# Attention A: the first key pair's PSUM evacuation split between ScalarE and VectorE, and the per-trip order on three engines rearranged

A Trainium2 kernel in raw Bass, reviewed for correctness before it was run.

## The reference

~~~python
import math
import jax, jax.numpy as jnp
from jax import lax
import numpy as np
D_MODEL = 1024
BATCH = 1
SEQ = 512
DEPTH = 2
DEC_BATCH = 8
DEC_SEQ = 16
PAST_LEN = 512
CHUNK = 64
Q_BLOCK = 128
N_A_LAYERS = max(1, DEPTH // 2)
N_B_LAYERS = DEPTH - N_A_LAYERS
HD_A = 64
H_A = D_MODEL // (2 * HD_A)
QA = H_A * 2 * HD_A
HD_B = 64
H_B = D_MODEL // HD_B
QB = H_B * HD_B
ROT_DIM = HD_A // 4
ROPE_THETA = 500000.0
D_FF = 2816
RMS_EPS = 1e-6
FORGET_BIAS_INIT = 2.0
kernel_name = 'yoco_diff_fox_macaron_stream_step'
def rms_norm(x, g):
    xf = x.astype(jnp.float32)
    y = xf * lax.rsqrt(jnp.mean(xf * xf, axis=-1, keepdims=True) + RMS_EPS)
    return (y * g.astype(jnp.float32)).astype(x.dtype)
def swiglu(x, w_gate, w_up, w_down):
    return (jax.nn.silu(x @ w_gate) * (x @ w_up)) @ w_down
def partial_rope(x, pos):
    half = ROT_DIM // 2
    inv_freq = jnp.power(ROPE_THETA, -jnp.arange(half, dtype=jnp.float32) * 2.0 / ROT_DIM)
    ang = pos[:, None] * inv_freq[None, :]
    shape = (pos.shape[0],) + (1,) * (x.ndim - 3) + (half,)
    cos = jnp.cos(ang).reshape(shape).astype(x.dtype)
    sin = jnp.sin(ang).reshape(shape).astype(x.dtype)
    x1 = x[..., :half]
    x2 = x[..., half:ROT_DIM]
    return jnp.concatenate([x1 * cos - x2 * sin, x2 * cos + x1 * sin, x[..., ROT_DIM:]], axis=-1)
def to_blocks(a):
    b, t = a.shape[:2]
    a = a.reshape((b, t // Q_BLOCK, Q_BLOCK) + a.shape[2:])
    return jnp.moveaxis(a, 1, 0)
def from_blocks(a):
    a = jnp.moveaxis(a, 0, 1)
    return a.reshape((a.shape[0], a.shape[1] * a.shape[2]) + a.shape[3:])
def diff_attn_prompt(q, k, v, lam):
    t = q.shape[1]
    scale = HD_A ** -0.5
    key_chunk = jnp.arange(t) // CHUNK
    def block(args):
        qb, bi = args
        qpos = bi * Q_BLOCK + jnp.arange(Q_BLOCK)
        mask = key_chunk[None, :] <= (qpos // CHUNK)[:, None]
        s = jnp.einsum('bqhcd,bkhcd->bhcqk', qb, k, preferred_element_type=jnp.float32) * scale
        p = jax.nn.softmax(jnp.where(mask, s, -jnp.inf), axis=-1)
        pd = p[:, :, 0] - lam * p[:, :, 1]
        return jnp.einsum('bhqk,bkhe->bqhe', pd.astype(v.dtype), v)
    out = lax.map(block, (to_blocks(q), jnp.arange(t // Q_BLOCK)))
    return from_blocks(out)
def diff_attn_sample(q, k_new, v_new, k_past, v_past, lam):
    p_len = k_past.shape[1]
    scale = HD_A ** -0.5
    s = jnp.concatenate([
        jnp.einsum('bqhcd,bkhcd->bhcqk', q, k_past, preferred_element_type=jnp.float32),
        jnp.einsum('bqhcd,bkhcd->bhcqk', q, k_new, preferred_element_type=jnp.float32)], axis=-1) * scale
    p = jax.nn.softmax(s, axis=-1)
    pd = (p[:, :, 0] - lam * p[:, :, 1]).astype(v_new.dtype)
    return (jnp.einsum('bhqk,bkhe->bqhe', pd[..., :p_len], v_past)
            + jnp.einsum('bhqk,bkhe->bqhe', pd[..., p_len:], v_new))
def fox_prompt(q, k, v, logf):
    t = q.shape[1]
    scale = HD_B ** -0.5
    f_cum = jnp.cumsum(logf, axis=1)
    f_key = jnp.transpose(f_cum, (0, 2, 1))
    kpos = jnp.arange(t)
    def block(args):
        qb, fq, bi = args
        qpos = bi * Q_BLOCK + jnp.arange(Q_BLOCK)
        s = jnp.einsum('bqhd,bkhd->bhqk', qb, k, preferred_element_type=jnp.float32) * scale
        s = s + jnp.transpose(fq, (0, 2, 1))[..., None] - f_key[:, :, None, :]
        s = jnp.where(kpos[None, :] <= qpos[:, None], s, -jnp.inf)
        p = jax.nn.softmax(s, axis=-1)
        return jnp.einsum('bhqk,bkhd->bqhd', p.astype(v.dtype), v)
    out = lax.map(block, (to_blocks(q), to_blocks(f_cum), jnp.arange(t // Q_BLOCK)))
    return from_blocks(out)
def fox_sample(q, k_new, v_new, logf_new, k_past, v_past, logf_past):
    p_len = k_past.shape[1]
    t = q.shape[1]
    scale = HD_B ** -0.5
    f_cum = jnp.cumsum(jnp.concatenate([logf_past.astype(jnp.float32), logf_new], axis=1), axis=1)
    f_bht = jnp.transpose(f_cum, (0, 2, 1))
    f_q = f_bht[:, :, p_len:]
    s_past = (jnp.einsum('bqhd,bkhd->bhqk', q, k_past, preferred_element_type=jnp.float32) * scale
              + f_q[..., None] - f_bht[:, :, None, :p_len])
    s_new = (jnp.einsum('bqhd,bkhd->bhqk', q, k_new, preferred_element_type=jnp.float32) * scale
             + f_q[..., None] - f_q[:, :, None, :])
    causal = jnp.tril(jnp.ones((t, t), dtype=bool))
    s_new = jnp.where(causal, s_new, -jnp.inf)
    p = jax.nn.softmax(jnp.concatenate([s_past, s_new], axis=-1), axis=-1).astype(v_new.dtype)
    return (jnp.einsum('bhqk,bkhd->bqhd', p[..., :p_len], v_past)
            + jnp.einsum('bhqk,bkhd->bqhd', p[..., p_len:], v_new))
def trunk(x, past, g_norm, w_ffn_gate, w_ffn_up, w_ffn_down, w_qkv_a, lambda_a, g_sub_a, w_o_a,
          g_kv_b, w_kv_b, w_f_b, b_f_b, w_q_b, w_o_b, g_final):
    b, t, _ = x.shape
    p0 = 0 if past is None else past[0].shape[2]
    pos = jnp.arange(t, dtype=jnp.float32) + p0
    a_k, a_v = [], []
    b_k = b_v = b_logf = None
    for l in range(DEPTH):
        if l == N_A_LAYERS:
            hkv = rms_norm(x, g_kv_b)
            kv = (hkv @ w_kv_b).reshape(b, t, 2, H_B, HD_B)
            b_k, b_v = kv[:, :, 0], kv[:, :, 1]
            b_logf = jax.nn.log_sigmoid((hkv @ w_f_b).astype(jnp.float32) + b_f_b.astype(jnp.float32))
        x = x + 0.5 * swiglu(rms_norm(x, g_norm[l, 0]), w_ffn_gate[l, 0], w_ffn_up[l, 0], w_ffn_down[l, 0])
        h = rms_norm(x, g_norm[l, 1])
        if l < N_A_LAYERS:
            qkv = h @ w_qkv_a[l]
            q = partial_rope(qkv[..., :QA].reshape(b, t, H_A, 2, HD_A), pos)
            k = partial_rope(qkv[..., QA:2 * QA].reshape(b, t, H_A, 2, HD_A), pos)
            v = qkv[..., 2 * QA:].reshape(b, t, H_A, 2 * HD_A)
            lam_init = 0.8 - 0.6 * math.exp(-0.3 * l)
            lq = lambda_a[l].astype(jnp.float32)
            lam = jnp.exp(jnp.sum(lq[0] * lq[1])) - jnp.exp(jnp.sum(lq[2] * lq[3])) + lam_init
            if past is None:
                o = diff_attn_prompt(q, k, v, lam)
            else:
                o = diff_attn_sample(q, k, v, past[0][l], past[1][l], lam)
            o = rms_norm(o, g_sub_a[l]) * (1.0 - lam_init)
            x = x + o.reshape(b, t, QA) @ w_o_a[l]
            a_k.append(k)
            a_v.append(v)
        else:
            j = l - N_A_LAYERS
            q = (h @ w_q_b[j]).reshape(b, t, H_B, HD_B)
            if past is None:
                o = fox_prompt(q, b_k, b_v, b_logf)
            else:
                o = fox_sample(q, b_k, b_v, b_logf, past[2], past[3], past[4])
            x = x + o.reshape(b, t, QB) @ w_o_b[j]
        x = x + 0.5 * swiglu(rms_norm(x, g_norm[l, 2]), w_ffn_gate[l, 1], w_ffn_up[l, 1], w_ffn_down[l, 1])
    y = rms_norm(x, g_final)
    return y, jnp.stack(a_k), jnp.stack(a_v), b_k, b_v, b_logf
def setup_inputs(seed: int = 0) -> dict:
    key = jax.random.key(seed)
    ks = jax.random.split(key, 22)
    D = D_MODEL
    def nrm(k, shape, scale):
        return scale * jax.random.normal(k, shape, dtype=jnp.float32)
    return {
        'x_prompt': nrm(ks[0], (BATCH, SEQ, D), 1.0),
        'x_sample': nrm(ks[1], (DEC_BATCH, DEC_SEQ, D), 1.0),
        'cache_a_k': nrm(ks[2], (N_A_LAYERS, DEC_BATCH, PAST_LEN, H_A, 2, HD_A), 1.0),
        'cache_a_v': nrm(ks[3], (N_A_LAYERS, DEC_BATCH, PAST_LEN, H_A, 2 * HD_A), 1.0),
        'cache_b_k': nrm(ks[4], (DEC_BATCH, PAST_LEN, H_B, HD_B), 1.0),
        'cache_b_v': nrm(ks[5], (DEC_BATCH, PAST_LEN, H_B, HD_B), 1.0),
        'cache_b_logf': jax.nn.log_sigmoid(FORGET_BIAS_INIT + nrm(ks[6], (DEC_BATCH, PAST_LEN, H_B), 1.0)),
        'g_norm': 1.0 + nrm(ks[7], (DEPTH, 3, D), 0.02),
        'w_ffn_gate': nrm(ks[8], (DEPTH, 2, D, D_FF), D ** -0.5),
        'w_ffn_up': nrm(ks[9], (DEPTH, 2, D, D_FF), D ** -0.5),
        'w_ffn_down': nrm(ks[10], (DEPTH, 2, D_FF, D), D_FF ** -0.5),
        'w_qkv_a': nrm(ks[11], (N_A_LAYERS, D, 3 * QA), D ** -0.5),
        'lambda_a': nrm(ks[12], (N_A_LAYERS, 4, HD_A), 0.1),
        'g_sub_a': 1.0 + nrm(ks[13], (N_A_LAYERS, 2 * HD_A), 0.02),
        'w_o_a': nrm(ks[14], (N_A_LAYERS, QA, D), QA ** -0.5),
        'g_kv_b': 1.0 + nrm(ks[15], (D,), 0.02),
        'w_kv_b': nrm(ks[16], (D, 2 * QB), D ** -0.5),
        'w_f_b': nrm(ks[17], (D, H_B), D ** -0.5),
        'b_f_b': FORGET_BIAS_INIT + nrm(ks[18], (H_B,), 0.1),
        'w_q_b': nrm(ks[19], (N_B_LAYERS, D, QB), D ** -0.5),
        'w_o_b': nrm(ks[20], (N_B_LAYERS, QB, D), QB ** -0.5),
        'g_final': 1.0 + nrm(ks[21], (D,), 0.02),
    }
def reference(x_prompt, x_sample, cache_a_k, cache_a_v, cache_b_k, cache_b_v, cache_b_logf,
              g_norm, w_ffn_gate, w_ffn_up, w_ffn_down, w_qkv_a, lambda_a, g_sub_a, w_o_a,
              g_kv_b, w_kv_b, w_f_b, b_f_b, w_q_b, w_o_b, g_final):
    y_prompt, new_a_k_prompt, new_a_v_prompt, new_b_k_prompt, new_b_v_prompt, new_b_logf_prompt = trunk(
        x_prompt, None, g_norm, w_ffn_gate, w_ffn_up, w_ffn_down, w_qkv_a, lambda_a, g_sub_a, w_o_a,
        g_kv_b, w_kv_b, w_f_b, b_f_b, w_q_b, w_o_b, g_final)
    y_sample, new_a_k_sample, new_a_v_sample, new_b_k_sample, new_b_v_sample, new_b_logf_sample = trunk(
        x_sample, (cache_a_k, cache_a_v, cache_b_k, cache_b_v, cache_b_logf),
        g_norm, w_ffn_gate, w_ffn_up, w_ffn_down, w_qkv_a, lambda_a, g_sub_a, w_o_a,
        g_kv_b, w_kv_b, w_f_b, b_f_b, w_q_b, w_o_b, g_final)
    return (y_prompt, y_sample,
            new_a_k_prompt, new_a_v_prompt, new_b_k_prompt, new_b_v_prompt, new_b_logf_prompt,
            new_a_k_sample, new_a_v_sample, new_b_k_sample, new_b_v_sample, new_b_logf_sample)
_drawn_inputs = setup_inputs
def setup_inputs(seed=0):
    import zlib
    import numpy as np
    out = dict(_drawn_inputs(seed))
    spreads = {}
    factors = {'g_sub_a': 4.038,
     'g_kv_b': 7.941,
     'g_final': 20.743,
     'cache_b_logf': 8.188,
     'b_f_b': 3.409}
    for name, (base, spread) in spreads.items():
        noise = np.random.default_rng([zlib.crc32(name.encode()), seed]).standard_normal(out[name].shape)
        drawn = base * np.exp(spread * noise) if base else spread * noise
        out[name] = __import__('jax').numpy.asarray(drawn.astype(out[name].dtype))
    for name, factor in factors.items():
        out[name] = (out[name] * factor).astype(out[name].dtype)
    return out
~~~

## The kernel before

This version passed the check below.

Parts that the change does not touch are left out, as marked.

~~~python
from contextlib import ExitStack, contextmanager
from functools import partial
import concourse.bass as bass
from concourse import mybir
F32 = mybir.dt.float32
F32R = mybir.dt.float32r
BF16 = mybir.dt.bfloat16
ALU = mybir.AluOpType
ACT = mybir.ActivationFunctionType
AX = mybir.AxisListType.X
P = 128
D = 1024
KB = D // P
NP, DB, DS = 512, 8, 16
T = NP + DB * DS
TB = T // P
HT = T // 2
FF = 2816
GROUPS = (2, 3, 3, 3)
PAIRS = FF // (2 * P)
PAST = 512
PB = PAST // P
PAIR = 8
HB = 16
EPS = 1e-6
SCALE = 0.125
NEG = -1e30
LAM_INIT = 0.2
IDENT, CAUSAL, CHUNKED, SPREAD, SAME, OTHER, STEP, QSEL, QTRI = (i * P for i in range(9))
COMP0 = 9 * P
COMP1 = COMP0 + 1
ROPE = COMP0 + 2
NCONST = ROPE + TB * 16
K_SPREAD, K_SAME, K_OTHER, K_STEP = P, 2 * P, 3 * P, 4 * P
K_COMP0 = K_STEP + DS
K_COMP1, K_ROPE = K_COMP0 + 1, K_COMP0 + 2
NKEPT = K_ROPE + TB * 16
M_EYE0, M_CAUSAL0, M_CHUNKED, M_EYE1, M_CAUSAL1, M_OWN, M_QTRI = (i * P for i in range(7))
M_PICK = 7 * P
M_QSEL = M_PICK + DB * 32
NMASK = M_QSEL + 32
QKV_TILES, KV_TILES, SQ_TILES = 24, 16, 8
ROW_TILES = 4
ROLES = ("W11", "S1", "S2", "W12", "S3", "S4", "W22")
ROLE_SLOT = dict(zip(ROLES, ("a", "b", "c", "hi0", "lo0", "hi1", "lo1")))
SUMS = ("S1", "S2", "S3", "S4")
STANDARD = ((("W11", "a"), ("W21", "b"), ("W12", "hi0"), ("W22", "lo0")), (("W11", "c"), ("W12", "lo1"), ("W21", "hi1"), ("W22", "hi0")))
EARLY = (1, 3)
ACT_SQUARES = 3
EARLY_ROLES = ("W11", "S1", "S2")
# ... lines 51 to 129 left out
PLAN = Plan()
UNIT, LOAD = PLAN.unit, PLAN.load
BASE = {name: UNIT[name, 0] for name in ("qkv", "oa", "kv", "wf", "kv_rest", "qb", "ob")}
SLOT = {name: LOAD[name, 0] % 2 for name in BASE}
EARLY_COUNT = {(f, 0, 0, role): 3 * n + m + 1 for n, f in enumerate(EARLY) for m, role in enumerate(EARLY_ROLES)}
# ... lines 135 to 144 left out
X_ORDERS = x_orders()
X_COUNT = [[{x: sum(len(X_ORDERS[e][i]) for e in range(f)) + n + 1 for n, x in enumerate(order)} for i, order in enumerate(X_ORDERS[f])]
           for f in range(4)]
X_SUM, X_HIGH, X_LOW = ([X_COUNT[f][i] for f in range(4)] for i in range(3))
for n, x in enumerate("123"):
    X_LOW[0].update({(x, k): X_LOW[0]["x", k if x == "1" else 4 + k] for k in range(4)})
FORGET = {name: n + 1 for n, name in enumerate(("absz_ready", "LT_read", "logf_done", "lfN_read", "EX_done", "new_read", "LO_ready"))}
STORED = {"ak": 32, "av": 64, "bk": 96, "bf": 160, "bv": 192}
QKV_ORDER = (2, 3, 0, 1, 4, 5)
def at_hooks(first, step, calls):
    return {first + step * i: call for i, call in enumerate(calls)}
LAST_PARTS = (slice(0, 3 * P), slice(3 * P, T))
FINAL = [(0, 0, 0), (1, 0, 1), (0, 1, 2), (1, 1, 3), (0, 2, 6), (1, 2, 4), (0, 3, 7), (1, 3, 0), (0, 4, 1), (1, 4, 2)]
# ... lines 158 to 170 left out
def yoco_stream_step(nc, x_prompt, x_sample, cache_a_k, cache_a_v, cache_b_k, cache_b_v, cache_b_logf,
# ... lines 172 to 175 left out
    with ExitStack() as ctx:
        ctx.enter_context(nc.allow_non_contiguous_dma("gate biases and log-forget rows"))
        def sb(name, shape, dt=F32):
            return ctx.enter_context(nc.sbuf_tensor(name, shape, dt))
        def lent(*specs):
            with ExitStack() as s:
                return [s.enter_context(nc.sbuf_tensor(*spec)) for spec in specs]
        sems = {}
        def sem(name):
            if name not in sems:
                sems[name] = ctx.enter_context(nc.semaphore(name))
# ... lines 187 to 212 left out
        PS = ctx.enter_context(nc.psum_tensor("PS", [P, 8, 512], F32))
# ... lines 214 to 268 left out
        FS = R1[:, 8192:8832], rB[:, :]
# ... lines 270 to 283 left out
        FP = R2[:, 4096:6144].rearrange("p (s c k) -> p s c k", s=2, c=2)
# ... lines 285 to 292 left out
        LN = R1[:, 5120:5632].rearrange("p (k m) -> p k m", k=PB)
        LT = R1[:, 5632:6144]
# ... lines 295 to 299 left out
        EX = R1[:, 8704:8832]
        FC = R1[:, 8832:9360]
        LO = R1[:, 9408:10048]
# ... lines 303 to 324 left out
        GSUB = gT[:, 64:65]
# ... lines 326 to 331 left out
        G_KV, G_FINAL = 6, 7
# ... lines 333 to 343 left out
        def _(sp):
# ... lines 345 to 362 left out
            def load_constants():
                sp.dma_start(cst[:, K_SPREAD:K_COMP0], shape_consts[:, SPREAD:STEP + DS]).then_inc(setup_in, 16)
                sp.dma_start(cst[:, K_COMP0:NKEPT], shape_consts[:, COMP0:NCONST]).then_inc(setup_in, 16)
                for c in range(2):
                    rows = slice(64 * c, 64 * c + 64)
                    sp.dma_start(mask_in[rows, 0:3 * P], shape_consts[0:64, IDENT:IDENT + 3 * P]).then_inc(setup_in, 16)
                    sp.dma_start(mask_in[rows, 3 * P:5 * P], shape_consts[64:P, IDENT:IDENT + 2 * P]).then_inc(setup_in, 16)
                sp.dma_start(mask_in[0:DB, 5 * P:6 * P], new_mask.rearrange("o (b k) -> (o b) k", b=DB)).then_inc(setup_in, 16)
                sp.dma_start(mask_in[:, 6 * P:8 * P], shape_consts[:, QSEL:QSEL + 2 * P]).then_inc(setup_in, 16)
                sp.dma_start(lamN[:, :], lambda_a.rearrange("l c d -> l (c d)").to_broadcast([P, 4 * 64])).then_inc(setup_in, 16)
# ... lines 373 to 501 left out
        def _(pool):
# ... lines 503 to 541 left out
            pool.wait_ge(sem("q_read"), PAIR)
            for b in range(DB):
                stage("B", b)
        @block.tensor
        def _(pe):
# ... lines 547 to 774 left out
            def head_flips(x, w, h):
                n = heads_turned[0]
                heads_turned[0] += 1
                if n >= 2:
                    pe.wait_ge(sem("heads_read"), n - 1)
                for t in range(PB):
                    last = flip(PS[:, 5 + h % 2, t * P:(t + 1) * P], nat[:, w, t, h * P:(h + 1) * P])
                last.then_inc(sem("heads_turned"), 1)
# ... lines 783 to 796 left out
            def first_keys(x, h, bank):
                pe.wait_ge(sem(f"k_in{x}{h // 4}"), 16)
                if h >= 2:
                    pe.wait_ge(sem("first_read" + x), h - 1)
                for k in range(PB):
                    last = flip(PS[:, bank, k * P:(k + 1) * P], Knat[:, h // 4, k, (h % 4) * P:(h % 4 + 1) * P])
                last.then_inc(sem("kt_ready" + x), 1)
            def prompt_scores(x, h, blocks):
                if h == PAIR:
                    return
# ... lines 807 to 811 left out
                    for c in range(2):
                        rows = slice(64 * c, 64 * c + 64)
                        pe.matmul(PS[:, c, at], qh[rows, h, t * P:(t + 1) * P], kT[rows, h, 0:(t + 1) * P], start=True, stop=False)
                    for c in range(2):
                        rows = slice(64 * c, 64 * c + 64)
                        out = PS[:, c, at.stop - P:at.stop]
                        if x == "A":
                            last = pe.matmul(out, mask(M_EYE0, P, rows), mask(M_CHUNKED, P, rows), start=False, stop=True)
                        else:
                            pe.matmul(out, mask(M_EYE0, P, rows), mask(M_CAUSAL0, P, rows), start=False, stop=False)
                            last = pe.matmul(out, mask(M_EYE1, P, rows), mask(M_CAUSAL1, P, rows), start=False, stop=True)
                last.then_inc(sem("s_ready" + x), len(blocks))
            def attend(x):
                parts = range(1 if x == "A" else 2)
                pT, qbd = turned_probs[x], queries[x]
                def key_pair(b, j):
                    if b == DB:
                        return
                    if j % 2 == 0:
                        pe.wait_ge(sem(f"k_in{x}{j // 2}"), b * 16 + 16)
                    if j == 0:
                        pe.wait_ge(sem("sexp_doneA" if x == "A" else "biasedB"), b * 2)
                        if x == "B" and b >= 2:
                            pe.wait_ge(sem("os_readB"), b - 1)
                        if x == "A" and b >= 3:
                            pe.wait_ge(sem("columns_readA"), b - 2)
                    else:
                        pe.wait_ge(sem("pairs_read" + x), (b - 1) * 4 + j)
                    for h in range(2):
                        at = (2 * j + h) % 4 * P
                        for k in range(PB):
                            for r in range(2):
                                to = (4 * h + k) * 64
                                last = half_flip(PS[:, 3 + 4 * r, to:to + 64], Knat[:, j // 2, k, at:at + P], r)
                    last.then_inc(sem("kt_ready" + x), 2)
                def turn(h, t):
                    n = h * 4 + t
                    pe.wait_ge(sem("p_ready" + x), n + 1)
                    if t == 0 and h > 0:
                        pe.wait_ge(sem("o_read" + x), h)
                        pe.wait_ge(sem("os_read" + x), h)
                    if n >= 1:
                        pe.wait_ge(sem("pt_read" + x), n)
# ... lines 855 to 860 left out
                def output_rows(h):
                    if h < 0:
                        return
                    pe.wait_ge(sem("pt_readA"), h * 4 + 4)
                    for t in range(PB):
                        q = slice(t * P, (t + 1) * P)
                        for k in range(t + 1):
                            last = pe.matmul(PS[:, 6, q], pT[:, 0, k, q], vN[:, k, h * P:(h + 1) * P], start=(k == 0), stop=(k == t))
                    last.then_inc(sem("o_readyA"), 1)
                def output_columns(h):
                    if h < 0:
                        return
                    pe.wait_ge(sem("pt_readB"), h * 4 + 4)
                    for k in range(PB):
                        for c in parts:
                            e = slice(64 * c, 64 * c + 64)
                            v = vN[:, k, h * P + e.start:h * P + e.stop]
                            last = pe.matmul(PS[e, output_bank(h), k * P:512], v, pT[:, c, k, k * P:512],
                                             start=(k == 0), stop=(k == PB - 1), skip_group_check=True)
                    last.then_inc(sem("o_readyB"), 1)
                def output_flips(h):
                    if h < 0:
                        return
                    pe.wait_ge(sem("on_scaled"), h + 1)
                    if h >= PAIR - 2:
                        pe.wait_ge(sem("columns_readA"), h)
                    for t in range(PB):
                        last = flip(PS[:, 7, t * P:(t + 1) * P], On[:, t * P:(t + 1) * P])
                    last.then_inc(sem("on_turned"), 1)
                def stream_scores(b):
                    if b >= 1:
                        pe.wait_ge(sem("pairs_read" + x), 4 * b)
                    else:
                        pe.wait_ge(sem("first_read" + x), PAIR)
                    pe.wait_ge(sem("q_staged" + x), 2 * b + 2)
                    if b >= 1:
                        for g in range(2):
                            pe.wait_ge(sem(f"oN_ready{x}{g}"), b)
                    quads = [(j, slice(32 * j, 32 * j + 32)) for j in range(4)]
                    for g in range(2):
                        for j, rows in quads:
                            pe.matmul(PS[rows, 2 + 2 * g, :], qbd[:, 4 * g + j, :], kTc[:, 4 * g + j, :], start=True, stop=True,
                                      tile_position=(0, 32 * j), skip_group_check=True)
                    for g in range(2):
                        for j, rows in quads:
                            pe.matmul(fresh(g)[rows], qbd[:, 4 * g + j, :], kT[:, 4 * g + j, NP:T], start=True, stop=False,
                                      tile_position=(0, 32 * j), skip_group_check=True)
# ... lines 908 to 915 left out
                def stream_turn(b):
                    pe.wait_ge(sem("sexp_done" + x), b * 2 + 2)
                    for g in range(2):
                        for k in range(PB):
                            for r in range(2):
                                at = (4 * g + k) * 64
                                last = half_flip(PS[:, 2 + 2 * r, at:at + 64], (t0, t1)[g][:, key_block(g, k)], r)
                    last.then_inc(sem("pd_ready" + x), 1)
                def stream_turn_new(b):
                    for r in range(2):
                        pe.wait_ge(sem(f"pd_read{x}{r}"), b * 2 + 1)
                    for g in range(2):
                        for r in range(2):
                            last = half_flip(PS[:, 2 + 2 * r, 64 * g:64 * g + 64], (t0, t1)[g][:, key_block(g, PB)], r)
                    last.then_inc(sem("pd_ready" + x), 1)
                def stream_values(b):
# ... lines 932 to 934 left out
                    for g in range(2):
                        for k in range(PB + 1):
                            for j in range(4):
                                e = slice((4 * g + j) * P, (4 * g + j + 1) * P)
                                v = Vc[:, k, e] if k < PB else vN[:, TB - 1, e]
                                last = pe.matmul(PS[32 * j:32 * j + 32, 2 + 2 * g, 0:P], (t2, sqacc)[g][:, k * P + 32 * j:k * P + 32 * j + 32], v,
                                                 start=(k == 0), stop=(k == PB), tile_position=(0, 32 * j), skip_group_check=True)
                        last.then_inc(sem("pv_ready" + x), 1)
                def stream_sums(b):
                    if b < 0:
                        return
# ... lines 946 to 956 left out
                            last = flip(PS[:, 5, g * P:(g + 1) * P], oN[:, g, :])
                    else:
                        pe.wait_ge(sem("pt_readB"), b * 4 + 4)
                        for g in range(2):
                            pe.wait_ge(sem(f"oN_readyB{g}"), b + 1)
                        for g in range(2):
                            for r in range(2):
                                last = half_flip(PS[:, 6 + r, 64 * g:64 * g + 64], oN[:, g, :], r)
                    last.then_inc(sem("os_turned" + x), 1)
                if x == "A":
                    prompt_scores(x, 0, (0, 1))
                    pe.wait_ge(sem("rows_read"), 6 * TB + 2)
                    pe.wait_ge(sem("tail_rows_read"), 1)
                    for i in range(PAIR):
                        stream_scores(i)
                        output_flips(i - 2)
                        stream_sums(i - 1)
                        output_rows(i - 1)
                        stream_flips(i - 1)
                        prompt_scores(x, i, (2,))
                        turn(i, 0)
                        key_pair(i + 1, 0)
                        stream_turn(i)
                        turn(i, 1)
                        key_pair(i + 1, 1)
                        prompt_scores(x, i, (3,))
                        stream_turn_new(i)
                        turn(i, 2)
                        key_pair(i + 1, 2)
                        stream_values(i)
                        key_pair(i + 1, 3)
                        prompt_scores(x, i + 1, (0, 1))
                        turn(i, 3)
                    output_flips(PAIR - 2)
                    stream_sums(PAIR - 1)
                    output_rows(PAIR - 1)
                    stream_flips(PAIR - 1)
                    return partial(output_flips, PAIR - 1)
                else:
                    prompt_scores(x, 0, (2,))
                    for i in range(PAIR):
                        stream_scores(i)
                        output_columns(i - 1)
                        stream_flips(i - 1)
                        prompt_scores(x, i, (3,))
                        turn(i, 0)
                        key_pair(i + 1, 0)
                        stream_turn(i)
                        turn(i, 1)
                        key_pair(i + 1, 1)
                        turn(i, 2)
                        stream_turn_new(i)
                        key_pair(i + 1, 2)
                        prompt_scores(x, i + 1, (0, 1))
                        stream_values(i)
                        key_pair(i + 1, 3)
                        prompt_scores(x, i + 1, (2,))
                        turn(i, 3)
                    stream_flips(PAIR - 1)
                    output_columns(PAIR - 1)
# ... lines 1017 to 1071 left out
            def past_logs():
                pe.wait_ge(sem("logf_in"), 64)
                pe.wait_ge(sem("col_root_ready"), 2)
                for k in range(PB):
                    last = flip(PS[:, 7, k * P:(k + 1) * P], LN[:, k, :])
                last.then_inc(sem("forget_turned"), 1)
# ... lines 1078 to 1095 left out
            def first_scores():
                pe.wait_ge(sem("q_read"), 1)
                prompt_scores("B", 0, (0, 1))
            ffn(2, (rows_done, tails_done), unseeded=(5, 6, 7))
            down("qb", KB, xn_hi, xn_lo, lambda k: (sem("xn_ready"), 2 * KB + k + 1), 3,
# ... lines 1101 to 1128 left out
        def _(act):
# ... lines 1130 to 1339 left out
            def first_keys(x, bank):
                for h in range(PAIR):
                    act.wait_ge(sem("kt_ready" + x), h + 1)
                    act.activation(kTc[:, h, :], PS[:, bank + h % 2, :], ACT.Copy).then_inc(sem("first_read" + x), 1)
            def tail_rows(tile, at):
                for t in range(2, TB):
# ... lines 1346 to 1351 left out
            def attend(x):
                pT, parts = turned_probs[x], 1 if x == "A" else 2
                def exps(h, t):
                    if h == PAIR:
                        return
# ... lines 1357 to 1364 left out
                    last.then_inc(sem("exp_done" + x), 1)
                def turned(h, t):
                    if h < 0:
                        return
                    act.wait_ge(sem("pt_ready" + x), h * 4 + t + 1)
                    if h >= 1:
                        act.wait_ge(sem("o_ready" + x), h)
                    for r in range(2):
                        at = t * P + 64 * r
                        last = act.activation(pT[:, :, 0:t + 1, at:at + 64],
                                              PS[:, 5 + r, 0:parts * (t + 1) * 64].rearrange("p (c k q) -> p c k q", c=parts, q=64),
                                              ACT.Copy)
                    last.then_inc(sem("pt_read" + x), 1)
                def key_pair(b, j):
                    if b == DB:
                        return
                    act.wait_ge(sem("kt_ready" + x), b * 8 + 2 * j + 2)
                    for r in range(2):
                        last = act.activation(kTc[:, 2 * j:2 * j + 2, :].rearrange("p h (k r q) -> p r (h k) q", k=PB, r=2)[:, r],
                                              PS[:, 3 + 4 * r, :].rearrange("p (n q) -> p n q", q=64), ACT.Copy)
                    last.then_inc(sem("pairs_read" + x), 1)
                def stream_exps(b):
                    for g in range(2):
                        act.wait_ge(sem("snb_ready" + x), b * 2 + g + 1)
                        p, s = (t0, t1)[g], st[:, 2 + g, :]
                        act.activation(p, stream(g) if x == "A" else p, ACT.Exp, bias=s[:, 2:3],
                                       scale=SCALE if x == "A" else 1.0,
                                       accum_out=s[:, 4:5]).then_inc(sem("sexp_done" + x), 1)
                def differences(b):
                    act.wait_ge(sem("pd_ready" + x), b * 2 + 1)
                    act.activation(turned_half(0), PS[:, 2, :].rearrange("p (g k q) -> p g k q", g=2, q=64), ACT.Copy).then_inc(
                        sem(f"pd_read{x}0"), 1)
                def new_differences(b):
                    act.wait_ge(sem("pd_ready" + x), b * 2 + 2)
                    act.activation(tt[:, 2:4, PAST:PAST + 64], PS[:, 2, 0:P].rearrange("p (g q) -> p g q", g=2), ACT.Copy).then_inc(
                        sem(f"pd_read{x}0"), 1)
                def result(b):
                    act.wait_ge(sem("pv_ready" + x), b * 2 + 1)
                    if b >= 1:
# ... lines 1404 to 1432 left out
                def high(h):
                    if h == PAIR - 1:
                        act.wait_ge(sem("columns_readA" if x == "A" else "o_readB"), PAIR)
                    else:
                        act.wait_ge(sem("os_read" + x), PAIR)
                    act.activation(act_hi[:, h, :], oT[:, h, :], ACT.Copy).then_inc(sem(f"o{x}_hi"), 1)
                exps(0, 0)
                exps(0, 1)
                if x == "A":
                    for i in range(PAIR):
                        turned(i - 1, 3)
                        if i:
                            exps(i, 0)
                            exps(i, 1)
                        stream_squares(i - 1)
                        stream_roots(i - 1)
                        stream_exps(i)
                        squares(i - 1)
                        turned(i, 0)
                        key_pair(i + 1, 0)
                        exps(i, 2)
                        differences(i)
                        turned(i, 1)
                        roots(i - 1)
                        key_pair(i + 1, 1)
                        new_differences(i)
                        turned(i, 2)
                        exps(i, 3)
                        key_pair(i + 1, 2)
                        result(i)
                        key_pair(i + 1, 3)
                    turned(PAIR - 1, 3)
                    stream_squares(PAIR - 1)
                    stream_roots(PAIR - 1)
                    high(0)
                    high(1)
                    squares(PAIR - 1)
                    high(2)
                    high(3)
                    roots(PAIR - 1)
                    for h in range(4, PAIR - 1):
                        high(h)
                    tile_high("oa", 1)
                    high(PAIR - 1)
                else:
                    for i in range(PAIR):
                        turned(i - 1, 3)
                        exps(i, 2)
                        stream_exps(i)
                        turned(i, 0)
                        key_pair(i + 1, 0)
                        differences(i)
                        turned(i, 1)
                        key_pair(i + 1, 1)
                        turned(i, 2)
                        exps(i, 3)
                        key_pair(i + 1, 2)
                        exps(i + 1, 0)
                        exps(i + 1, 1)
                        key_pair(i + 1, 3)
                    tile_high("ob", 0)
                    turned(PAIR - 1, 3)
                    for h in range(PAIR):
                        high(h)
# ... lines 1497 to 1651 left out
        def _(dve):
# ... lines 1653 to 1937 left out
            def attend(x):
                def score_peaks(h, t):
# ... lines 1940 to 1945 left out
                    return last
                def peaks(h, blocks):
                    if h == PAIR:
                        return
# ... lines 1950 to 1957 left out
                    dve.tensor_scalar(s[:, :, 2:4], s[:, :, 0:2], -SCALE if x == "A" else -1.0, None, ALU.mult).then_inc(
                        sem("nb_ready" + x), len(blocks))
                def combine(h, t):
                    if h == PAIR:
                        return
                    s, p0, p1 = row_stats(t), probs(x, t)[:, 0, :], probs(x, t)[:, 1, :]
                    dve.wait_ge(sem("exp_done" + x), h * 4 + t + 1)
                    if x == "A":
                        own = ost[:, h % 2 * 4 + t:h % 2 * 4 + t + 1]
                        dve.reciprocal(s[:, 5:6], s[:, 5:6]).then_inc(step, 1)
                        dve.wait_ge(step, count.next())
                        dve.scalar_tensor_tensor(out=s[:, 6:7], in0=s[:, 5:6], scalar=neg_lam, in1=own, op0=ALU.mult,
                                                 op1=ALU.mult).then_inc(step, 1)
                        dve.wait_ge(step, count.next())
                        dve.scalar_tensor_tensor(out=p0, in0=p1, scalar=s[:, 6:7], in1=p0, op0=ALU.mult,
                                                 op1=ALU.add).then_inc(sem("p_readyA"), 1)
                    else:
                        dve.reciprocal(s[:, 4:6], s[:, 4:6]).then_inc(step, 1)
                        dve.wait_ge(step, count.next())
                        dve.tensor_scalar(p0, p0, s[:, 4:5], None, ALU.mult)
                        dve.tensor_scalar(p1, p1, s[:, 5:6], None, ALU.mult).then_inc(sem("p_readyB"), 1)
                def stream_peaks(b):
                    dve.wait_ge(sem("ss_ready" + x), b + 1)
                    for g in range(2):
                        s = st[:, 2 + g, :]
                        if x == "A":
                            last = dve.reduce_max(s[:, 0:1], stream(g), AX).then_inc(step, 1)
                            count.next()
                        else:
                            dve.wait_ge(sem("f_inB"), b * 64 + 64)
                            dve.tensor_tensor_reduce(out=(t0, t1)[g], in0=stream(g), in1=forget_at(b, g), scale=SCALE,
                                                     scalar=-3e38, op0=ALU.add, op1=ALU.max,
                                                     accum_out=s[:, 0:1]).then_inc(sem("biasedB"), 1)
                    if x == "A":
                        dve.wait_ge(step, count.off + count.n)
                    else:
                        dve.wait_ge(sem("biasedB"), b * 2 + 2)
# ... lines 1995 to 1998 left out
                def stream_norms(b):
# ... lines 2000 to 2006 left out
                    dve.tensor_scalar(factor, total, comp, None, ALU.mult).then_inc(sem("norm_readyA"), 1)
                def differences(b):
                    dve.wait_ge(sem("pd_ready" + x), b * 2 + 1)
                    dve.tensor_copy(turned_half(1), PS[:, 4, :].rearrange("p (g k q) -> p g k q", g=2, q=64)).then_inc(
                        sem(f"pd_read{x}1"), 1)
                def new_differences(b):
                    dve.wait_ge(sem("pd_ready" + x), b * 2 + 2)
                    for r in range(1 if x == "A" else 0, 2):
                        at = PAST + 64 * r
                        dve.tensor_copy(tt[:, 2:4, at:at + 64], PS[:, 2 + 2 * r, 0:P].rearrange("p (g q) -> p g q", g=2)).then_inc(
                            sem(f"pd_read{x}{r}"), 1)
                def result(b):
                    if b >= 1:
                        dve.wait_ge(sem("os_turned" + x), b)
# ... lines 2021 to 2053 left out
                def sums(h):
# ... lines 2055 to 2059 left out
                    count.next()
                    dve.reduce_sum(ost[:, 8:12], Sq.rearrange("p (t e) -> p t e", t=PB), AX).then_inc(step, 1)
                    dve.wait_ge(step, count.next())
                    dve.tensor_tensor(add, add, ost[:, 8:12], ALU.add).then_inc(sem("on_summed"), 1)
                def scale_rows(h):
                    if h < 0:
                        return
                    dve.wait_ge(sem("on_root"), h + 1)
                    r = ost[:, 12:16].rearrange("p (t o) -> p t o", o=1).to_broadcast([P, PB, P])
                    rows = On.rearrange("p (t e) -> p t e", t=PB)
                    dve.tensor_tensor(rows, rows, r, ALU.mult).then_inc(sem("on_scaled"), 1)
                def output_columns(h):
# ... lines 2072 to 2077 left out
                        dve.wait_ge(sem("o_readyB"), h + 1)
                        dve.tensor_copy(oT[:, h, 0:NP], PS[:, output_bank(h), :]).then_inc(sem("o_readB"), 1)
                def low_part(h):
                    dve.wait_ge(sem(f"o{x}_hi"), h + 1)
                    dve.tensor_tensor(act_lo[:, h, :], oT[:, h, :], act_hi[:, h, :].bitcast(F32), ALU.subtract).then_inc(
                        sem(f"o{x}_split"), 1)
                if x == "B":
                    peaks(0, (0, 1))
                    queries_out(KB - 1)
                dve.memset(queries[x], 0.0).then_inc(sem("qbd_clear" + x), 1)
                if x == "A":
                    peaks(0, (0, 1))
                    for i in range(PAIR):
                        combine(i, 0)
                        stream_peaks(i)
                        output_columns(i - 2)
                        stream_scale(i - 1)
                        combine(i, 1)
                        output_rows(i - 1)
                        stream_output(i - 1)
                        peaks(i, (2,))
                        stream_norms(i)
                        differences(i)
                        sums(i - 1)
                        combine(i, 2)
                        scale_rows(i - 1)
                        peaks(i, (3,))
                        new_differences(i)
                        combine(i, 3)
                        result(i)
                        peaks(i + 1, (0, 1))
                    output_columns(PAIR - 2)
                    stream_scale(PAIR - 1)
                    output_rows(PAIR - 1)
                    stream_output(PAIR - 1)
                    for h in range(3):
                        low_part(h)
                    sums(PAIR - 1)
                    low_part(3)
                    scale_rows(PAIR - 1)
                    for h in range(4, PAIR - 1):
                        low_part(h)
                    dve.wait_ge(w_split, UNIT["oa", 1])
                    tile_low("oa", 1)
                    output_columns(PAIR - 1)
                    low_part(PAIR - 1)
                else:
                    combine(0, 0)
                    for i in range(PAIR):
                        peaks(i, (2,))
                        stream_peaks(i)
                        output_columns(i - 1)
                        stream_output(i - 1)
                        combine(i, 1)
                        combine(i, 2)
                        peaks(i, (3,))
                        differences(i)
                        stream_norms(i)
                        new_differences(i)
                        peaks(i + 1, (0, 1))
                        combine(i, 3)
                        result(i)
                        combine(i + 1, 0)
                    dve.wait_ge(w_split, UNIT["ob", 0])
                    dve.wait_ge(sem("pt_readyB"), PAIR * 4 - 1)
# ... lines 2143 to 2234 left out
            count.next()
            pick = masks[:, M_PICK:M_PICK + DB * 32].rearrange("p (b m) -> p b m", b=DB)
            dve.tensor_copy(pick, ident[:, 0:DB].rearrange("p (b o) -> p b o", o=1).to_broadcast([P, DB, 32])).then_inc(step, 1)
            dve.wait_ge(step, count.next())
            dve.tensor_copy(mask(M_OWN, P, slice(0, DB)), mask_in[0:DB, 5 * P:6 * P]).then_inc(sem("masks_made"), 1)
            for c in range(2):
                dve.tensor_tensor_reduce(out=t0[:, 64 * c:64 * c + 64], in0=lamN[:, 128 * c:128 * c + 64],
# ... lines 2242 to 2298 left out
            dve.wait_ge(sem("forget_step"), FORGET["lfN_read"])
            same = cst[:, K_SAME:K_SAME + P].rearrange("p (b h) -> p b h", b=DB)
            new = lfN[:, TB - 1:TB, :].to_broadcast([P, DB, HB])
            dve.tensor_tensor(EX.rearrange("p (b h) -> p b h", b=DB), same, new, ALU.mult).then_inc(sem("forget_step"), 1)
            dve.wait_ge(sem("forget_turned"), 3)
            dve.tensor_copy(small[:, 16:32], PS[:, 7, 0:DS]).then_inc(sem("forget_step"), 1)
# ... lines 2305 to 2309 left out
            dve.tensor_scalar(LO[:, 0:PAST], FC[:, 0:PAST], -1.0 / SCALE, None, ALU.mult)
            mine = FC[:, PAST:PAST + DS].rearrange("p (o t) -> p o t", o=1).to_broadcast([P, DB, DS])
            dve.tensor_tensor(EX.rearrange("p (b h) -> p b h", b=DB), same, mine, ALU.mult).then_inc(step, 1)
            dve.wait_ge(step, count.next())
            dve.scalar_tensor_tensor(out=LO[:, PAST:T], in0=EX, scalar=-1.0 / SCALE, in1=cst[:, K_OTHER:K_OTHER + P],
# ... lines 2315 to 2364 left out
_INS = ['x_prompt', 'x_sample', 'cache_a_k', 'cache_a_v', 'cache_b_k', 'cache_b_v', 'cache_b_logf', 'g_norm', 'w_ffn_gate',
        'w_ffn_up', 'w_ffn_down', 'w_qkv_a', 'lambda_a', 'g_sub_a', 'w_o_a', 'g_kv_b', 'w_kv_b', 'w_f_b', 'b_f_b', 'w_q_b',
        'w_o_b', 'g_final']
_OUTS = [(1, NP, D), (DB, DS, D), (1, 1, NP, 8, 2, 64), (1, 1, NP, 8, 128), (1, NP, HB, 64), (1, NP, HB, 64), (1, NP, HB),
         (1, DB, DS, 8, 2, 64), (1, DB, DS, 8, 128), (DB, DS, HB, 64), (DB, DS, HB, 64), (DB, DS, HB)]
def shape_constants():
    import numpy as np
# ... lines 2372 to 2385 left out
    for t in range(TB):
# ... lines 2387 to 2389 left out
        c[:, ROPE + 16 * t + 8:ROPE + 16 * t + 16] = np.sin(ang)
    own = np.where(np.arange(P)[None, :] // DS == np.arange(DB)[:, None], 0, NEG).astype(np.float32)
    return c, own.reshape(1, DB * P)
def kernel(**inputs):
# ... lines 2394 to 2400 left out
    for name in [*_INS, *consts]:
        a = _np.ascontiguousarray(inputs[name] if name in inputs else consts[name])
        arrays[f"in_{name}_dram"] = a
        args.append(nc.dram_tensor(f"in_{name}_dram", a.shape, _mybir.dt.from_np(a.dtype), kind="ExternalInput").ap())
    for i, shape in enumerate(_OUTS):
        args.append(nc.dram_tensor(f"out_{i}_dram", shape, F32, kind="ExternalOutput").ap())
    args.append(nc.dram_tensor("f_prompt_scr", (HB, NP), F32, kind="Internal").ap())
    args.append(nc.dram_tensor("f_sample_scr", (P, T), F32, kind="Internal").ap())
# ... lines 2409 to 2412 left out
~~~

## The change

In pass A, the first transposed key pair of each stream after stream 0 leaves PSUM on two engines: ScalarE copies the lower halves from bank 3 and VectorE copies the upper halves from bank 7 in `first_pair_uppers`. `pairs_readA` therefore rises by five per stream instead of four, and the TensorE waits are rescaled through `reads` and `first_pair_reads`. The trip order on TensorE, ScalarE and VectorE is rearranged so that key flips, stream turns and score block 2 start earlier and the row-norm work moves off the critical path. Pass B keeps its old counts and order.

~~~diff
--- before.py
+++ after.py
@@ -823,8 +823,9 @@
                 last.then_inc(sem("s_ready" + x), len(blocks))
             def attend(x):
                 parts = range(1 if x == "A" else 2)
                 pT, qbd = turned_probs[x], queries[x]
+                reads, first_pair_reads = (5, 2) if x == "A" else (4, 1)
                 def key_pair(b, j):
                     if b == DB:
                         return
                     if j % 2 == 0:
@@ -835,9 +836,9 @@
                             pe.wait_ge(sem("os_readB"), b - 1)
                         if x == "A" and b >= 3:
                             pe.wait_ge(sem("columns_readA"), b - 2)
                     else:
-                        pe.wait_ge(sem("pairs_read" + x), (b - 1) * 4 + j)
+                        pe.wait_ge(sem("pairs_read" + x), (b - 1) * reads + first_pair_reads + j - 1)
                     for h in range(2):
                         at = (2 * j + h) % 4 * P
                         for k in range(PB):
                             for r in range(2):
@@ -888,9 +889,9 @@
                         last = flip(PS[:, 7, t * P:(t + 1) * P], On[:, t * P:(t + 1) * P])
                     last.then_inc(sem("on_turned"), 1)
                 def stream_scores(b):
                     if b >= 1:
-                        pe.wait_ge(sem("pairs_read" + x), 4 * b)
+                        pe.wait_ge(sem("pairs_read" + x), reads * b)
                     else:
                         pe.wait_ge(sem("first_read" + x), PAIR)
                     pe.wait_ge(sem("q_staged" + x), 2 * b + 2)
                     if b >= 1:
@@ -968,23 +969,23 @@
                     pe.wait_ge(sem("rows_read"), 6 * TB + 2)
                     pe.wait_ge(sem("tail_rows_read"), 1)
                     for i in range(PAIR):
                         stream_scores(i)
+                        stream_sums(i - 1)
+                        prompt_scores(x, i, (2,))
                         output_flips(i - 2)
-                        stream_sums(i - 1)
                         output_rows(i - 1)
                         stream_flips(i - 1)
-                        prompt_scores(x, i, (2,))
-                        turn(i, 0)
                         key_pair(i + 1, 0)
                         stream_turn(i)
+                        turn(i, 0)
+                        key_pair(i + 1, 1)
+                        stream_turn_new(i)
+                        prompt_scores(x, i, (3,))
                         turn(i, 1)
-                        key_pair(i + 1, 1)
-                        prompt_scores(x, i, (3,))
-                        stream_turn_new(i)
-                        turn(i, 2)
                         key_pair(i + 1, 2)
                         stream_values(i)
+                        turn(i, 2)
                         key_pair(i + 1, 3)
                         prompt_scores(x, i + 1, (0, 1))
                         turn(i, 3)
                     output_flips(PAIR - 2)
@@ -1378,9 +1379,9 @@
                 def key_pair(b, j):
                     if b == DB:
                         return
                     act.wait_ge(sem("kt_ready" + x), b * 8 + 2 * j + 2)
-                    for r in range(2):
+                    for r in range(1 if x == "A" and j == 0 else 2):
                         last = act.activation(kTc[:, 2 * j:2 * j + 2, :].rearrange("p h (k r q) -> p r (h k) q", k=PB, r=2)[:, r],
                                               PS[:, 3 + 4 * r, :].rearrange("p (n q) -> p n q", q=64), ACT.Copy)
                     last.then_inc(sem("pairs_read" + x), 1)
                 def stream_exps(b):
@@ -1446,22 +1447,22 @@
                             exps(i, 1)
                         stream_squares(i - 1)
                         stream_roots(i - 1)
                         stream_exps(i)
+                        exps(i, 2)
+                        key_pair(i + 1, 0)
+                        differences(i)
+                        turned(i, 0)
+                        key_pair(i + 1, 1)
                         squares(i - 1)
-                        turned(i, 0)
-                        key_pair(i + 1, 0)
-                        exps(i, 2)
-                        differences(i)
+                        new_differences(i)
                         turned(i, 1)
+                        key_pair(i + 1, 2)
+                        exps(i, 3)
+                        result(i)
+                        turned(i, 2)
+                        key_pair(i + 1, 3)
                         roots(i - 1)
-                        key_pair(i + 1, 1)
-                        new_differences(i)
-                        turned(i, 2)
-                        exps(i, 3)
-                        key_pair(i + 1, 2)
-                        result(i)
-                        key_pair(i + 1, 3)
                     turned(PAIR - 1, 3)
                     stream_squares(PAIR - 1)
                     stream_roots(PAIR - 1)
                     high(0)
@@ -1975,8 +1976,14 @@
                         dve.reciprocal(s[:, 4:6], s[:, 4:6]).then_inc(step, 1)
                         dve.wait_ge(step, count.next())
                         dve.tensor_scalar(p0, p0, s[:, 4:5], None, ALU.mult)
                         dve.tensor_scalar(p1, p1, s[:, 5:6], None, ALU.mult).then_inc(sem("p_readyB"), 1)
+                def first_pair_uppers(b):
+                    if b == DB:
+                        return
+                    dve.wait_ge(sem("kt_readyA"), b * 8 + 2)
+                    dve.tensor_copy(kTc[:, 0:2, :].rearrange("p h (k r q) -> p r (h k) q", k=PB, r=2)[:, 1],
+                                    PS[:, 7, :].rearrange("p (n q) -> p n q", q=64)).then_inc(sem("pairs_readA"), 1)
                 def stream_peaks(b):
                     dve.wait_ge(sem("ss_ready" + x), b + 1)
                     for g in range(2):
                         s = st[:, 2 + g, :]
@@ -2089,24 +2096,25 @@
                     peaks(0, (0, 1))
                     for i in range(PAIR):
                         combine(i, 0)
                         stream_peaks(i)
+                        peaks(i, (2,))
                         output_columns(i - 2)
                         stream_scale(i - 1)
-                        combine(i, 1)
                         output_rows(i - 1)
                         stream_output(i - 1)
-                        peaks(i, (2,))
+                        first_pair_uppers(i + 1)
+                        differences(i)
+                        combine(i, 1)
                         stream_norms(i)
-                        differences(i)
+                        new_differences(i)
+                        peaks(i, (3,))
+                        combine(i, 2)
                         sums(i - 1)
-                        combine(i, 2)
+                        result(i)
+                        combine(i, 3)
+                        peaks(i + 1, (0, 1))
                         scale_rows(i - 1)
-                        peaks(i, (3,))
-                        new_differences(i)
-                        combine(i, 3)
-                        result(i)
-                        peaks(i + 1, (0, 1))
                     output_columns(PAIR - 2)
                     stream_scale(PAIR - 1)
                     output_rows(PAIR - 1)
                     stream_output(PAIR - 1)
~~~

## The check

The check is the build for the chip, then a run in the instruction-level simulator with its race detector on. The run must end, and the outputs must be finite and agree with the reference within bounds. The ways it can end:

A. it passes
B. a data race: two accesses to the same memory (SBUF, PSUM or DRAM) that nothing orders, a PSUM bank conflict among them
C. a semaphore race: a wait that different increments can meet, or an increment or clear that is not ordered with a wait and can change what the wait sees
D. deadlock or hang: instructions wait on each other for ever, whether the build finds the cycle, the simulator stops, or the run times out
E. NaN or inf turns up in an output or on the way
F. wrong values: finite, but they differ from the reference by more than the check allows
G. a read of memory that was never written or still holds another tile's data, or an access out of bounds
H. the build refuses the kernel: no space, an operand or instruction that the hardware rules do not allow, or a check of the builder such as low-precision accumulation
I. the chip stops the program with an error

## The review, before the run

**`pairs_readA` counts.** Per stream, ScalarE adds 4 (j = 0..3) and VectorE adds 1.
- `key_pair(b, j)` waits for `(b - 1) * 5 + 2 + j - 1`. For b = 1 that is 2, 3, 4, and for b = 2 it is 7, 8, 9.
- `stream_scores(b)` waits for 5b, and `key_pair(b + 1, 0)` follows it on TensorE, so no increments of an older stream are outstanding.
- Value 5i+2 needs both the ScalarE and the VectorE increment, because ScalarE's j = 1 copy needs `kt_readyA` from the flips behind that wait.
- The two increments are unordered with each other, but no wait uses 5i+1, so the sum is unambiguous.
- For B, `reads` = 4 and `first_pair_reads` = 1 give back `(b-1)*4+j` and `4*b`.

The kernel otherwise tends to give each engine its own semaphore (`pd_readA0`/`pd_readA1`, `oN_readyA{g}`). A strict detector might dislike this sharing.

**Bank 7.** `first_pair_uppers(b)` waits for `kt_readyA >= b*8+2`, the same value as ScalarE's j = 0 copy. The next flips into bank 7 wait for both copies. `output_flips(i-2)` follows `stream_scores(i)` and its 5i wait. `key_pair(i+1, 0)` waits for `columns_readA >= i-1`, which `output_columns(i-2)` supplies earlier in the VectorE trip. ScalarE reads bank 3 meanwhile, so there is no bank conflict.

**`kTc`.** The two engines write disjoint 64-column halves, as `turned_half(0)` and `turned_half(1)` already do. The previous readers are earlier TensorE matmuls covered by `kt_readyA`. The next reader waits for 5(i+1). The rearranged shapes are 8 by 64 on both sides.

**Deadlock, one trip.**
- TensorE flips pair 0 after `stream_flips(i-1)`, which needs work VectorE does before `first_pair_uppers`.
- ScalarE reaches its j = 0 copy after `exps(i,2)`, which needs `peaks(i,(2,))`. That now follows `stream_peaks(i)` and needs only score block 2.
- `stream_turn_new(i)` needs both `differences(i)`, and neither sits behind it.
- `scale_rows(i-1)` ends the VectorE trip and needs `roots(i-1)`, the last ScalarE call. That needs `sums(i-1)`, which is earlier on VectorE.
- `output_flips(i-1)` in the next trip then finds `on_scaled`.
- b = 8 returns early on all three engines.

No cycle was found.

**Banks 5 and 6.** `turn(i,0)` still waits for `o_readA` and `os_readA`. `output_rows` still waits for `pt_readA`, and `stream_flips` stays behind it. Banks 2 and 4 keep their explicit `sexp_done` and `pd_read` waits. `stream_sums` now precedes `output_flips`. Its bank is not shown, and bank 7 would be a problem, but bank 5 or 6 fits better.

**Row-norm state.** The `own` columns alternate with h. `sums(i-1)` still precedes `peaks(i+1,(0,1))`, which releases the exps that overwrite that half of `ost`. `On` is protected by `output_columns(i-2)`, which waits for its flips before `output_rows(i-1)` rewrites it. `squares(i-1)` moves behind `turned(i,0)`. That is safe if VectorE's `output_rows` releases `o_readA`, the likely arrangement.

**Least trusted place: `row_stats(t)` and `probs("A", t)`.** `exps(i,2)` now runs before `turned(i,0)`, and `exps(i,3)` before `turned(i,2)`. `peaks(i,(3,))` also precedes `combine(i,2)`. If t = 2 and t = 3 shared a slot, ScalarE's new sum could race with the reciprocal of `s[:, 5:6]`. Pass B already runs block 2's exps before `turned(i,0)`, and `peaks(i+1,(0,1))` before `combine(i,3)`, so its stat slots are more than two. That proves slot 3 distinct from 0 and 1, but not from 2. Four small slots is the natural layout.

**Numerics and build.** The values are the same, copied by another engine. VectorE already copies flipped PSUM data in the same form. The build risk is small.

A 60%, B 16%, C 11%, D 4%, E 1%, F 4%, G 2%, H 1%, I 1%.

Forecast: A

## The result

The version passed the check. It also gave the right result on a Trainium2 chip.

## Which parts matter

Each of these was run through the same check:

- the change without its part at lines 839 to 839 (from `pe.wait_ge(sem("pairs_read" + x), (b - 1) * 4 + j)`) of the kernel before: failed with a semaphore race ("SemaphoreRace: PE (I-5819) waits for semaphore $182 pairs_readA >= 1, which can be met by DVE (I-27541) (incremented it to 1) and also by Activation (I-22144) (incremented it to 2): on hardware the wait may pass after either.")
- the change without its part at lines 892 to 987 (from `pe.wait_ge(sem("pairs_read" + x), 4 * b)`) of the kernel before: failed with a data race ("RaceCondition: Single-core race (core 0) / READ(R1) without proper synchronization with prior op WRITE(R1) which is Activation instruction #430, but this READ is only synchronized with Activation instructions through #429. / Prior Instruction I-22171 : ACT Activation wait:S[kt_readyA]>=16 out=[dt.float32@R1_set+7168:[[14144, 128], [128, 8], [1, 64]]] in=[dt.float32@PS_set+1536:[[4096, 128], [1, 512]], 0, 1, 0] func=ActivationFunctionType.Copy ")
- the change without its part at lines 1979 to 2108 (from `def stream_peaks(b):`) of the kernel before: deadlocked ("DeadlockException: Deadlock detected! / simulate(): machine quiescent with 56 timeline(s) still parked — deadlock: /   core 0 I-1180: parked on SemWait { wait: SyncWait { sync_type: semaphore, id: 144, ant_name: Some("ss_readyA"), wait_mode: sem_ge_imm, wait_value: Some(2), wait_reg: None }, receive_overhead_ns: 35 }")

## Why

The riskiest place is the semaphore that two engines now share. In pass A, ScalarE's `key_pair` adds four to `pairs_readA` per stream and VectorE's `first_pair_uppers` adds one. Within a stream, the two increments for pair 0 have no order between them, so a wait for 5(b-1)+1 could be met by either engine.

The new line avoids that value: `pe.wait_ge(sem("pairs_read" + x), (b - 1) * reads + first_pair_reads + j - 1)`. For b = 1 it waits for 2, 3 and 4. The value 2 needs both halves of pair 0, whichever came first. ScalarE's j = 1 copy cannot supply one of them early, because it waits for `kt_readyA` from flips that stand behind that same wait.

The run without this line decides the point. The old formula gives (1 - 1) * 4 + 1 = 1 at b = 1, j = 1. The detector named exactly that: "PE (I-5819) waits for semaphore $182 pairs_readA >= 1, which can be met by DVE" and "also by Activation". Sharing a counter was accepted. Waiting on the ambiguous value was not.

The next risk is the reader of `kTc`. `stream_scores(b)` now waits for `reads * b`, which is 5 at b = 1. With the old `4 * b`, ScalarE's j = 3 copy would be the increment left uncovered.

The run without lines 892 to 987 agrees with that. It reports a READ of R1 against an Activation write with `wait:S[kt_readyA]>=16`, reading from `PS_set+1536`. By `b * 8 + 2 * j + 2`, 16 is b = 1, j = 3, and 1536 / 512 is bank 3. That part also holds the TensorE reordering, so the run does not isolate the count. The message fits the count.

The third run removes VectorE's helper and its new trip order. In trip 0, TensorE runs `key_pair(1, 0)`, `stream_turn(0)`, `turn(0, 0)`, then `key_pair(1, 1)`, which waits for 2. ScalarE's `key_pair(1, 0)` brings the counter to 1. Its next `key_pair(1, 1)` waits for `kt_readyA` 12, which comes from the flips behind TensorE's wait.

The missing increment is VectorE's, so TensorE never reaches `stream_scores(1)`, and a wait for `ss_readyA` 2 stays parked. The message does not print which engine holds that wait. The printed part of the trace does not show the `pairs_readA` wait itself.

In the printed trip of pass A, TensorE flips into bank 7 from two helpers. `output_flips(i - 2)` comes after `stream_scores(i)` with its 5i wait, so both key halves have been read. In the other direction, `key_pair(i + 1, 0)` waits for `columns_readA` to reach i - 1. `output_columns(i - 2)` comes before `first_pair_uppers(i + 1)` in the VectorE trip. Dropping either wait was not run.

Overwriting `kTc` is ordered by `kt_readyA`, since the flips follow the previous stream's score matmuls on TensorE. ScalarE and VectorE write disjoint 64-column halves. `key_pair` and `first_pair_uppers` both return at b = 8, so the counter ends at 35, which is what `stream_scores(7)` waits for.

The late `roots` and `scale_rows` hold because `output_flips(i - 2)` uses `on_scaled` from the previous trip. `scale_rows(i - 2)` supplies it at the end of that trip without needing TensorE's next one.

The full run settles the left-out helpers only as a whole: the stat slots, the bank of `stream_sums` and the waits inside `squares` and `output_rows`. No run isolates ScalarE's reordering.

## On a chip

This version also gave the right result on a Trainium2 chip, so nothing stays open about those values, though that result does not show every order in which ScalarE and VectorE may raise `pairs_readA`. That such an order can differ rests on the tool message "on hardware the wait may pass after either", and the counts in the printed waits make the order irrelevant to them. ScalarE and VectorE drain banks 3 and 7, which are different banks, so the collision rule in the Trainium skill's "PSUM — Partial Sum Buffer" does not touch that pair of reads.

## The review in hindsight

The forecast was right. The deciding step was "Value 5i+2 needs both the ScalarE and the VectorE increment", together with "no wait uses 5i+1". The run with the old line failed on exactly the value 1. The review also counted `5i` for `stream_scores`, and the second run shows a race consistent with waiting one short.

The deadlock section traced the trip with VectorE's helper in place and found no cycle, which the full run bears out.

One remark was weaker than its own count: "A strict detector might dislike this sharing." The detector objected only where a wait could be met by either increment. The doubt about `row_stats(t)` rested on left-out lines and was marked as the least trusted place. The pass closes it only as a whole.

## What to carry to other kernels

When a copy is split between two engines that raise one semaphore, list every value that the counter takes and mark those that can be reached while one of the two increments is still missing. A wait that stands for both copies may not use a marked value; for the value that needs both increments, check also that no later increment of either engine can reach it early. Then rescale every other wait on that counter, because a reader left on the old total can pass before its last copy. Also check that each added count has a matching increment in the code, since a raised wait without it deadlocked here.
